# Two transformer layers with several attention kinds, pooling and an MLP

A Trainium2 kernel in raw Bass, and a series of changes to it. Each change is traced through the code, then its result is given.

For each of two layers the tensor engine turns `xres`, multiplies it by the input projection chunk by chunk into PSUM banks, runs the attention tasks, and then does the output projection and the MLP. Weights stream through a ring of `RING` units. Scalar makes the high part of each unit and Pool or vector the low part, and `products` sums three matmuls per step. Scalar empties the projection banks with `copy_in`, vector and Pool rotate the queries and keys, and the tensor engine transposes them through PSUM. Every order between engines comes from counted semaphores, most of whose targets `nth` offsets by layer.

## The inputs

The reference program's inputs, by name, type and shape:

~~~text
x: float32 [1, 512, 1024]
w_in: float32 [2, 1024, 2578]
lam_q1: float32 [2, 32]
lam_k1: float32 [2, 32]
lam_q2: float32 [2, 32]
lam_k2: float32 [2, 32]
subln_g: float32 [2, 64]
w_pool: float32 [2, 4, 64, 64]
pool_scale: float32 [2, 256]
cmp_pe_k: float32 [2, 32, 64]
cmp_pe_v: float32 [2, 32, 64]
w_cmp_k: float32 [2, 32, 64, 64]
w_cmp_v: float32 [2, 32, 64, 64]
w_out: float32 [2, 1024, 1024]
ln1_g: float32 [2, 1024]
ln1_b: float32 [2, 1024]
w_up: float32 [2, 1024, 4096]
w_down: float32 [2, 4096, 1024]
ln2_g: float32 [2, 1024]
ln2_b: float32 [2, 1024]
~~~

## The kernel

This version passes the check below. Parts that the changes do not touch are left out, as marked.

~~~python
from contextlib import ExitStack
import numpy as np
from concourse import mybir
F32 = mybir.dt.float32
F32R = mybir.dt.float32r
BF16 = mybir.dt.bfloat16
ALU = mybir.AluOpType
ACT = mybir.ActivationFunctionType
AX = mybir.AxisListType
P = 128
SEQ, D, DEPTH = 512, 1024, 2
TT = SEQ // P
KT = D // P
A_HEADS, A_DQ, DV = 6, 32, 64
C_HEADS, HG = 6, 3
N_IN = 2578
GATES = 18
WINDOWS = (2, 4, 8, 16)
N_CMP = 31
ALPHA = (2 * DEPTH) ** 0.25
LN_EPS, RMS_EPS = 1e-5, 1e-6
A_SCALE, C_SCALE = A_DQ ** -0.5, 64 ** -0.5
NEG = -1.0e30
O_VA, O_U, O_QC, O_KCM, O_VCM, O_KSL, O_VSL, O_KWI, O_VWI, O_G = (
    768, 1152, 1408, 1792, 1920, 2048, 2176, 2304, 2432, 2560)
T_QA, T_KA, T_VCM, T_U, T_QC, T_KCM, T_KSL, T_KWI, T_END = 0, 384, 768, 896, 1152, 1536, 1664, 1792, 1920
V_A, V_SL, V_WI, V_END = 0, 384, 512, 640
PIECES = ((0, 768, True, T_QA), (O_VA, 384, False, V_A), (O_U, 256, "boxes", 0),
          (O_QC, 384, "by_half", T_QC),
          (O_KCM, 128, True, T_KCM), (O_VCM, 128, True, T_VCM), (O_KSL, 128, True, T_KSL),
          (O_VSL, 128, False, V_SL), (O_KWI, 128, True, T_KWI), (O_VWI, 128, False, V_WI), (O_G, GATES, None, 0))
Q_KA, Q_VCM, Q_U, Q_QC, Q_KCM, Q_KSL, Q_KWI = 3, 6, 7, 9, 12, 13, 14
TURN_EARLY = ((12, 4), (6, 5), (0, 6), (3, 7)), ((1, 0), (4, 1), (2, 2), (5, 3))
N_MLP = 16
PARAMS = 20
M_POOL, M_C, M_A = 0, 2, 5
MLP = (("up", 0), ("up", 1), ("up", 2), ("up", 3), ("down", 0), ("down", 1), ("up", 4), ("up", 5),
       ("down", 2), ("down", 3), ("up", 6), ("up", 7), ("down", 4), ("down", 5), ("down", 6), ("down", 7))
IN_COLS = (((0, 384),), ((384, 384),), ((O_KCM, 256),), ((O_QC, 384),), ((O_VA, 384),), ((O_KSL, 128), (O_KWI, 128), (O_G, GATES)),
           ((O_U, 256), (O_VSL, 128), (O_VWI, 128)))
IN_CHUNKS = len(IN_COLS)
LAST = IN_CHUNKS - 1
U_IN, U_LAST, U_OUT, U_MLP = 0, 4 * LAST, 4 * IN_CHUNKS, 4 * IN_CHUNKS + 8
UNITS = U_MLP + 4 * N_MLP
RING = 4
TURN_BANK = (4, 0)
PARTS = ((0, 1), (2,), (3,))
BOTH = 6
PAIR = 2 * len(PARTS)
TASKS_A = 3 * PAIR
TILES_C = (((2, 0), (0, 0)), ((2, 1), (0, 1)), ((1, 0), (1, 1)), ((3, 0),), ((3, 1),))
PAIR_C = len(TILES_C)
TASKS = TASKS_A + 3 * PAIR_C
LAST_BANK, P_BANK = 4, 5
LAST_AT = {0: (0, 1), 1: (2,), 2: (3,), 3: (4,), 4: (5,), 5: (6,), 6: (7,), 7: (8,), 8: (9,), 9: (10,), 10: (11,), 11: (12,),
           12: (13, 14), 13: (15,)}
LAST_COPIED = {2: 0, 6: 1, 10: 2, 14: 3}
V_BANK = (7, 4)
OUT_SPLIT = (20, 25, 26, 30)
OUT_LOW = (22, 26, 27, 32)
SIDE = {2: (("compress", 0, 5), ("turn", 9, 6)), 4: (("turn", 10, 5), ("turn", 11, 6)), 6: (("cmp_scores", 0, 5), ("cmp_scores", 1, 6)),
# ... lines 62 to 64 left out
SIDES = sum(len(v) for v in SIDE.values())
SIDE_FIRST = {t: sum(len(SIDE[v]) for v in SIDE if v < t) for t in SIDE}
SIDE_END = {t: SIDE_FIRST[t] + len(SIDE[t]) for t in SIDE}
K_ID, K_BLK = 0, 128
K_ROPE = 256
ROPE_W = 16 + 32 + 16 + 32 + 32 + 64 + 32 + 64
R_CAQ, R_SAQ, R_CAK, R_SAK, R_CCK, R_SCK, R_CCQ, R_SCQ = 0, 16, 48, 64, 96, 128, 192, 224
BAND = P + 16
K_BAND = K_ROPE + TT * ROPE_W
K_FIRST = K_BAND + 4 * BAND
K_CM = K_FIRST + 4 * P
K_CB = K_CM + TT
K_LAM = K_CB + TT * 32
K_HALF = K_LAM + 2 * DEPTH
K_END = K_HALF + 1
K_MASK = K_END
# ... lines 81 to 127 left out
def turns(t):
    return t >= TASKS_A or t % 2 == 1
def turn_number(t):
    return t // 2 if t < TASKS_A else TASKS_A // 2 + t - TASKS_A
TURNS = turn_number(TASKS)
# ... lines 133 to 136 left out
PER_LAYER = dict(
# ... lines 138 to 150 left out
CHUNKS = [("in", c) for c in range(IN_CHUNKS)] + [("out", 0), ("out", 1)] + list(MLP)
def build(nc, x, w_in, lam_q1, lam_k1, lam_q2, lam_k2, subln_g, w_pool, pool_scale, cmp_pe_k, cmp_pe_v,
          w_cmp_k, w_cmp_v, w_out, ln1_g, ln1_b, w_up, w_down, ln2_g, ln2_b, consts, out):
    ctx = ExitStack()
    with ctx:
# ... lines 156 to 217 left out
        ps = ctx.enter_context(nc.psum_tensor("ps", [P, 8, 512], F32))
# ... lines 219 to 228 left out
        def turned_source(q, tt):
            kept, col = kept_of(q * P)
            return kept[:, tt, col:col + P]
        def sem(name):
            return ctx.enter_context(nc.semaphore(name))
# ... lines 234 to 236 left out
        def nth(name, layer, n):
            return layer * PER_LAYER[name] + n
# ... lines 239 to 329 left out
        def rotate(tensor_tensor, link, tt, parts):
            base = parts[0][0]
            flat = ktmp[:] if base >= T_KSL else tmp[:].rearrange("p a c -> p (a c)")
            kept, off = kept_of(base)
            off = base - off
            k = K_ROPE + ROPE_W * tt
            for col, heads, dim, _, sc in parts:
                w, half = heads * dim, dim // 2
                xv = kept[:, tt, col - off:col - off + w].rearrange("p (h a d) -> p h a d", a=2, d=half)
                tv = flat[:, col - base:col - base + w].rearrange("p (h a d) -> p h a d", a=2, d=half)
                for a in range(2):
                    s = kc[:, k + sc + a * half:k + sc + (a + 1) * half].unsqueeze(1).to_broadcast([P, heads, half])
                    last = tensor_tensor(tv[:, :, a, :], xv[:, :, 1 - a, :], s, ALU.mult)
            link(last)
            for col, heads, dim, cc, _ in parts:
                w, half = heads * dim, dim // 2
                c = kc[:, k + cc:k + cc + half].unsqueeze(1).to_broadcast([P, 2 * heads, half])
                xf = kept[:, tt, col - off:col - off + w].rearrange("p (h d) -> p h d", d=half)
                last = tensor_tensor(xf, xf, c, ALU.mult)
            link(last)
            total = sum(h * d for _, h, d, _, _ in parts)
            whole = kept[:, tt, base - off:base - off + total]
            return tensor_tensor(whole, whole, flat[:, 0:total], ALU.add)
        @block.sync
        def _(sp):
# ... lines 355 to 423 left out
            for tt in range(3):
                sp.wait_ge(s_out_last, tt + 1)
                sp.dma_start(out[0, tt * P:(tt + 1) * P, :], xres[:, tt]).then_inc(s_stored, 16)
            for half in range(2):
                sp.wait_ge(s_out_last, 4 + half)
                c = slice(512 * half, 512 * half + 512)
                sp.dma_start(out[0, 3 * P:4 * P, c], xres[:, 3, c]).then_inc(s_stored, 16)
            sp.wait_ge(s_stored, 16 * (TT + 1))
        @block.gpsimd
        def _(pool):
            chain = [0]
            def link(ins):
                ins.then_inc(s_chain_pool, 1)
                chain[0] += 1
                pool.wait_ge(s_chain_pool, chain[0])
            def split(layer, a, b):
                for u in range(a, b):
                    g = layer * UNITS + u
                    pool.wait_ge(s_hi_ready, nth("hi_ready", layer, u + 1))
                    if g >= RING:
                        pool.wait_ge(s_unit_used, g - RING + 1)
                    nc.gpsimd.tensor_tensor(unit_of(w_lo, u), unit_of(raw, u), unit_of(w_hi, u).bitcast(F32),
                                            ALU.subtract).then_inc(s_lo_ready, 1)
            def rstd_of(layer, ln):
                for tt in range(TT):
                    pool.wait_ge(s_stats, nth("stats", layer, TT * ln + tt + 1))
                    nc.gpsimd.tensor_tensor(rstd[:, tt:tt + 1], mv[:, tt, 1:2], kc[:, K_HALF:K_HALF + 1], ALU.pow) \
                        .then_inc(s_rstd, 1)
# ... lines 452 to 468 left out
            for layer in range(DEPTH):
                split(layer, 4, U_LAST - 2)
                pool.wait_ge(s_const_in, 32)
                pool.wait_ge(s_turned_act, nth("turned_act", layer, 2))
                pool.wait_ge(s_par_ready, nth("par_ready", layer, 1))
                pool.wait_ge(s_value_weights, nth("value_weights", layer, 16))
                link(rows_to_compress(1))
                split(layer, U_LAST - 2, U_LAST)
                link(rows_to_compress(0))
                nc.gpsimd.memset(ktmp[:, 0:1], 0.0).then_inc(s_cmp_rows, 1)
                split(layer, U_LAST, U_OUT)
                def rope_k(tt):
                    pool.wait_ge(s_in_copied, nth("in_copied", layer, TT * (LAST - 1) + tt + 1))
                    rotate(nc.gpsimd.tensor_tensor, link, tt, ((T_KSL, 4, 64, R_CCK, R_SCK),)).then_inc(s_roped_k, 1)
                    pool.wait_ge(s_roped_k, nth("roped_k", layer, tt + 1))
                def over24(a):
                    return cst[:, a, :].rearrange("p (i s) -> p i s", i=TT).unsqueeze(3).to_broadcast([P, TT, 6, 32])
                pool.wait_ge(s_cmp_rows, nth("cmp_rows", layer, 1))
                for tt in range(TT):
                    rope_k(tt)
                pool.wait_ge(s_cmp_max, nth("cmp_max", layer, 1))
                nc.gpsimd.tensor_tensor(cmp_s, cmp_s, over24(0), ALU.subtract).then_inc(s_cmp_shifted, 1)
                pool.wait_ge(s_cmp_factor, nth("cmp_factor", layer, 1))
                nc.gpsimd.tensor_tensor(cmp_s, cmp_s, over24(3), ALU.mult).then_inc(s_cmp_probs, 1)
                split(layer, U_OUT + 4, U_MLP + 2)
# ... lines 494 to 499 left out
        def _(pe):
            mm = nc.tensor.matmul
            def turn_half(layer, ln, half):
                tiles = (2 * half, 2 * half + 1)
                for tt in tiles:
                    if ln:
                        pe.wait_ge(s_x_normed, nth("x_normed", layer, tt + 1))
                    elif layer:
                        pe.wait_ge(s_x_normed, nth("x_normed", layer - 1, TT + tt + 1))
                    else:
                        pe.wait_ge(s_x_in[tt], 16)
                for c in range(KT // 2):
                    if c == 2 and not (half or ln or layer):
                        for n in range(2):
                            pe.wait_ge(s_x_rest[n], 16)
                    if half:
                        pe.wait_ge(s_xt_scaled, nth("xt_scaled", layer, 2 * KT * ln + 2 * c + 2))
                    for kt in (2 * c, 2 * c + 1):
                        for tt in tiles:
                            o = 256 * (kt % 2) + P * (tt % 2)
                            last = nc.tensor.transpose(ps[:, TURN_BANK[ln] + c, o:o + P], xres[:, tt, kt * P:(kt + 1) * P], ident)
                    last.then_inc(s_xt_turned, 1)
            def gemm_halves(layer, ln, s, bank):
                up = CHUNKS[s][0] == "up"
                for half in range(2):
# ... lines 525 to 530 left out
                    for k, some in steps:
                        u = 4 * s + k // 2
                        if k >= ready:
                            if half == 0 and k % 2 == 0:
                                pe.wait_ge(s_lo_ready, nth("lo_ready", layer, u + 1))
                                pe.wait_ge(s_hi_ready, nth("hi_ready", layer, u + 1))
                            pe.wait_ge(s_xt_ready, nth("xt_ready", layer, 2 * KT * ln + KT * half + k + 1))
                            ready = k + 1
# ... lines 539 to 545 left out
                        if half and k % 2:
                            last.then_inc(s_unit_used, 1)
                        if half == 0 and k == 4:
                            turn_half(layer, ln, 1)
            def products(s, k, b, bank, a_hi, a_lo, cols=slice(0, SEQ)):
                first, end = k == 0, k == KT - 1
                u = 4 * s + k // 2
                wh, wl = unit_of(w_hi, u)[:, k % 2, :], unit_of(w_lo, u)[:, k % 2, :]
                c = slice(b * P, (b + 1) * P)
                if CHUNKS[s][0] == "up":
                    o = ps[:, bank + b, cols]
                    mm(o, wl[:, c], a_hi[:, k, cols], start=first, stop=False)
                    mm(o, wh[:, c], a_hi[:, k, cols], start=False, stop=False)
                    return mm(o, wh[:, c], a_lo[:, k, cols], start=False, stop=end)
                o = ps[:, bank + b, 0:unit_width(u)]
                mm(o, a_lo[:, k, c], wh, start=first, stop=False)
                mm(o, a_hi[:, k, c], wh, start=False, stop=False)
                return mm(o, a_hi[:, k, c], wl, start=False, stop=end)
            def gemm(layer, s, bank, a_hi, a_lo, ready, units=range(4), by_bank=0, ahead=None, halfway=None, between=None):
                def unit_ready(q):
                    pe.wait_ge(s_lo_ready, nth("lo_ready", layer, 4 * s + q + 1))
                    pe.wait_ge(s_hi_ready, nth("hi_ready", layer, 4 * s + q + 1))
                for q in units:
                    if by_bank and q >= by_bank:
                        break
                    unit_ready(q)
                    for k in (2 * q, 2 * q + 1):
                        ready(k)
                        for b in range(4):
                            last = products(s, k, b, bank, a_hi, a_lo)
                    last.then_inc(s_unit_used, 1)
                    if q == 1 and halfway:
                        halfway()
                if by_bank:
                    for b in range(4):
                        for k in range(2 * by_bank, KT):
                            if b == 0:
                                if k % 2 == 0:
                                    unit_ready(k // 2)
                                ready(k)
                            last = products(s, k, b, bank, a_hi, a_lo)
                            if b == 3 and k % 2:
                                last.then_inc(s_unit_used, 1)
                            if b == 3 and k == 5 and ahead:
                                ahead()
                        if b < 3:
                            last.then_inc(s_bank_done, 1)
                        if b < 2 and between:
                            between(b)
# ... lines 595 to 645 left out
            def turn_p(layer, t):
                pe.wait_ge(s_probs, nth("probs", layer, t + 1))
                pe.wait_ge(s_p_copied, nth("p_copied", layer, turn_number(t)))
                if t == 1:
                    pe.wait_ge(s_in_copied, nth("in_copied", layer, TT * LAST))
                if t < TASKS_A and t - 1 in SIDE:
                    pe.wait_ge(s_side_emptied, nth("side_emptied", layer, SIDE_END[t - 1]))
                for hh in range(2):
                    for j in range(task_width(t) // P):
                        last = nc.tensor.transpose(ps[:, P_BANK + hh, j * P:(j + 1) * P], probs_of(t)[:, hh, j * P:(j + 1) * P], ident)
                last.then_inc(s_p_turned, 1)
            def values(layer, t):
                pair, tiles = task(t)
                pe.wait_ge(s_p_copied, nth("p_copied", layer, turn_number(t) + 1))
                turned = turned_of(t)
                if t < TASKS_A and t % PAIR == 1 and pair:
                    pe.wait_ge(s_oa_squared, nth("oa_squared", layer, pair))
                elif t == TASKS_A:
                    pe.wait_ge(s_in_copied, nth("in_copied", layer, TT * IN_CHUNKS))
                    pe.wait_ge(s_oa_squared, nth("oa_squared", layer, 3))
                elif t == TASKS_A + PAIR_C:
                    pe.wait_ge(s_side_emptied, nth("side_emptied", layer, SIDES))
                elif t == TASKS_A + 2 * PAIR_C:
                    pe.wait_ge(s_oc_mixed, nth("oc_mixed", layer, 1))
                if t < TASKS_A:
                    for _, i, m, n, at_ in tiles:
                        for j in range(i + 1):
                            for hh in range(2):
                                v = V_A + 64 * (2 * pair + hh)
                                last = mm(ps[64 * hh:64 * hh + 64, V_BANK[0], i * P:n], proj_v[:, j, v:v + 64],
                                          turned[:, hh, at_ + j * P:at_ + (j + 1) * P], start=j == 0, stop=j == i)
                else:
                    bank = V_BANK[pair % 2]
                    if (t - TASKS_A) % PAIR_C == 0:
                        for hh in range(2):
                            slot = 2 * pair + hh
                            b = 32 * (slot % 4)
                            mm(ps[64 * hh:64 * hh + 64, bank, :].rearrange("p (i q) -> p i q", i=TT), vcmp[b:b + 32, :],
                               cmp_pt[b:b + 32, :, slot // 4, :], start=True, stop=False, skip_group_check=True)
                    for _, i, m, n, at_ in tiles:
                        for j in range(i + 1):
                            for hh in range(2):
                                v = (V_WI if m else V_SL) + 64 * hh
                                last = mm(ps[64 * hh:64 * hh + 64, bank, i * P:n], proj_v[:, j, v:v + 64],
                                          turned[:, hh, at_ + j * P:at_ + (j + 1) * P], start=False,
                                          stop=m == 1 and j == i, skip_group_check=True)
                last.then_inc(s_pv, 1)
# ... lines 693 to 697 left out
            def side_step(layer, kind, c, bank):
# ... lines 699 to 737 left out
                else:
                    pe.wait_ge(s_cmp_probs, nth("cmp_probs", layer, 1))
                    pe.wait_ge(s_in_copied, nth("in_copied", layer, TT * IN_CHUNKS))
                    for i in range(2):
                        for m, rl in ((0, P), (1, 64)):
                            o = 256 * i + 128 * m
                            src = cmp_s[:, 2 * c + i, 4 * m:4 * m + rl // 32, :].rearrange("p s n -> p (s n)")
                            last = nc.tensor.transpose(ps[0:rl, bank, o:o + P], src, ident)
                last.then_inc(s_side_ready, 1)
            def turn_early(layer, n):
                pe.wait_ge(s_roped_a, nth("roped_a", layer, TT))
                if n == 0:
                    pe.wait_ge(s_roped_m, nth("roped_m", layer, TT))
                    pe.wait_ge(s_in_copied, nth("in_copied", layer, 4 * TT))
                else:
                    pe.wait_ge(s_in_copied, nth("in_copied", layer, 5 * TT))
                for q, bank in TURN_EARLY[n]:
                    for tt in range(TT):
                        last = nc.tensor.transpose(ps[:, bank, tt * P:(tt + 1) * P], turned_source(q, tt), ident)
                    last.then_inc(s_turned, 1)
            def last_chunk(layer, n):
                b, q = n // 4, n % 4
                if q == 0:
                    pe.wait_ge(s_in_copied, nth("in_copied", layer, TT * LAST + b if b else TT * (LAST - 1) + 1))
                for k in (2 * q, 2 * q + 1):
                    if b == 0 and k % 2 == 0:
                        pe.wait_ge(s_lo_ready, nth("lo_ready", layer, U_LAST + k // 2 + 1))
                        pe.wait_ge(s_hi_ready, nth("hi_ready", layer, U_LAST + k // 2 + 1))
                    last = products(LAST, k, b, LAST_BANK - b, xt_hi, xt_lo)
                    if b == 3 and k % 2:
                        last.then_inc(s_unit_used, 1)
                    elif k == KT - 1:
                        last.then_inc(s_last_done, 1)
            pe.wait_ge(s_ident_in, 16)
            for layer in range(DEPTH):
                if layer == 0:
                    turn_half(0, 0, 0)
                for k, s in enumerate(range(LAST)):
                    if k >= 2:
                        pe.wait_ge(s_in_copied, nth("in_copied", layer, TT * (k - 1)))
                    if k == 2:
                        pe.wait_ge(s_par_ready, nth("par_ready", layer, 1))
                    if k == LAST - 1:
                        pe.wait_ge(s_turned_act, nth("turned_act", layer, 2))
                        pe.wait_ge(s_turned_dve, nth("turned_dve", layer, 2))
                    def turn_parameters():
                        pe.wait_ge(s_params, nth("params", layer, PER_LAYER["params"]))
                        pe.wait_ge(s_xt_ready, nth("xt_ready", layer, 2 * KT))
                        pe.wait_ge(s_in_copied, nth("in_copied", layer, 1))
                        nc.tensor.transpose(ps[:, 0, 0:32], ln_raw[0:32, :], ident[0:32, 0:32])
                        for n in range(2):
                            last = nc.tensor.transpose(ps[:, 0, 32 + 32 * n:64 + 32 * n], pe_raw[0:32, n, :], ident[0:32, 0:32])
                        last.then_inc(s_par_turned, 1)
                    def first_scores(t):
                        if t == 0:
                            pe.wait_ge(s_masks, 1)
                            pe.wait_ge(s_turned_dve, nth("turned_dve", layer, 4))
                            pe.wait_ge(s_turned_act, nth("turned_act", layer, 4))
                            scores_of_both(layer, 0)
                    if k == 0:
                        gemm_halves(layer, 0, s, 0)
                    else:
                        gemm(layer, s, 4 * (k % 2), xt_hi, xt_lo, lambda kt: None, by_bank=2 if k == LAST - 1 else 0,
                             halfway=(lambda: turn_early(layer, k - 4)) if k >= 4 else turn_parameters if k == 1 else None,
                             between=first_scores if k == LAST - 1 else None)
                def mixed(k):
                    if k == M_POOL:
                        pe.wait_ge(s_pool_mixed, nth("pool_mixed", layer, 2))
                    elif k >= M_A:
                        pe.wait_ge(s_oa_mixed, nth("oa_mixed", layer, k - M_A + 1))
                    elif k >= M_C:
                        pe.wait_ge(s_oc_mixed, nth("oc_mixed", layer, k - M_C + 1))
                def first_of_out(layer, t):
                    pe.wait_ge(s_exped, nth("exped", layer, t + 1))
                    pe.wait_ge(s_lo_ready, nth("lo_ready", layer, U_OUT + 1))
                    pe.wait_ge(s_hi_ready, nth("hi_ready", layer, U_OUT + 1))
                    for k in range(2):
                        mixed(k)
                        for b in (2 * (t % 2), 2 * (t % 2) + 1):
                            last = products(IN_CHUNKS, k, b, 0, mt_hi, mt_lo)
                    if t == TASKS - 1:
                        last.then_inc(s_unit_used, 1)
                def second_of_out(layer, k):
                    pe.wait_ge(s_lo_ready, nth("lo_ready", layer, U_OUT + 2))
                    pe.wait_ge(s_hi_ready, nth("hi_ready", layer, U_OUT + 2))
                    mixed(k)
                    for b in range(4):
                        last = products(IN_CHUNKS, k, b, 0, mt_hi, mt_lo)
                    if k == 3:
                        last.then_inc(s_unit_used, 1)
                for t in range(TASKS):
                    if t < 2 * BOTH - 2 and t % 2:
                        scores_of_both(layer, t + 1)
                    for n in LAST_AT.get(t, ()):
                        last_chunk(layer, n)
                    if 2 * BOTH - 2 <= t < TASKS - 2:
                        scores(layer, t + 2)
                    if t >= TASKS - 2:
                        first_of_out(layer, t)
                    if t > TASKS_A:
                        values(layer, t - 1)
                        turn_p(layer, t)
                    else:
                        if turns(t):
                            turn_p(layer, t)
                        if t >= 1 and turns(t - 1):
                            values(layer, t - 1)
                    if t in SIDE:
                        side(layer, t)
                second_of_out(layer, 2)
                values(layer, TASKS - 1)
                second_of_out(layer, 3)
                gemm(layer, IN_CHUNKS, 0, mt_hi, mt_lo, mixed, (2, 3))
                gemm(layer, IN_CHUNKS + 1, 4, mt_hi, mt_lo, mixed, by_bank=2, ahead=lambda: turn_half(layer, 1, 0))
                for k in range(N_MLP):
                    kind, c = MLP[k]
                    if k >= 2:
                        pe.wait_ge(s_mlp_evac, nth("mlp_evac", layer, 4 * (k - 1)))
                    if k == 0:
                        gemm_halves(layer, 1, IN_CHUNKS + 2, 4)
                    elif kind == "up":
                        gemm(layer, IN_CHUNKS + 2 + k, 4 * ((k + 1) % 2), xt_hi, xt_lo, lambda kt: None)
                    else:
                        g = c // 2
                        a = (he_hi, he_lo) if g % 2 == 0 else (mt_hi, mt_lo)
                        gemm(layer, IN_CHUNKS + 2 + k, 4 * ((k + 1) % 2), *a,
                             lambda kt: pe.wait_ge(s_hid_ready, nth("hid_ready", layer, 8 * g + kt + 1)), by_bank=0 if k < N_MLP - 1 else 2 if layer < DEPTH - 1 else 1,
                             ahead=(lambda: turn_half(layer + 1, 0, 0)) if layer < DEPTH - 1 else None)
        @block.scalar
        def _(act):
            A = nc.scalar.activation
            done = [0]
            def split_to(layer, end):
                for u in range(done[0], min(end, UNITS)):
                    g = layer * UNITS + u
                    act.wait_ge(s_raw[u % RING], raw_landed(layer, u))
                    if g >= RING:
                        act.wait_ge(s_unit_used, g - RING + 1)
                    A(unit_of(w_hi, u), unit_of(raw, u), ACT.Copy).then_inc(s_hi_ready, 1)
                done[0] = max(done[0], min(end, UNITS))
            def scale_x(layer, ln, half, tiles=range(KT)):
                gi = 2 if ln == 0 else 0
                for kt in tiles:
                    s = 2 * KT * ln + KT * half + kt
                    act.wait_ge(s_xt_turned, nth("xt_turned", layer, KT * ln + 4 * half + kt // 2 + 1))
                    if KT * half + kt >= 4:
                        act.wait_ge(s_xt_ready, nth("xt_ready", layer, s - 3))
                    A(x_part(kt), ps[:, TURN_BANK[ln] + kt // 2, 256 * (kt % 2):256 * (kt % 2) + 256], ACT.Identity,
                      scale=lnp[:, gi, kt:kt + 1], bias=lnp[:, gi + 1, kt:kt + 1]).then_inc(s_xt_scaled, 1)
            def split_and_scale(layer, ln, u):
                split_to(layer, u + (2 if layer or ln else 1))
                scale_x(layer, ln, 0, (0, 1))
                if layer == 0 and ln == 0:
                    split_to(layer, 2)
                scale_x(layer, ln, 0, (2, 3))
                split_to(layer, u + 3)
                scale_x(layer, ln, 0, (4, 5))
                split_to(layer, u + 4)
                scale_x(layer, ln, 0, (6, 7))
                scale_x(layer, ln, 1)
            def copy_in(layer, k, b):
                bank = LAST_BANK if k == LAST else 4 * (k % 2) + b
                at_ = 0
                for c0, wide in IN_COLS[k]:
                    for o, n, turn, to in PIECES:
                        lo, hi = max(o, c0), min(o + n, c0 + wide)
                        if lo >= hi:
                            continue
                        from_ = ps[:, bank, at_ + lo - c0:at_ + hi - c0]
                        to += lo - o
                        if turn is None:
                            last = A(gates[:, b, :], from_, ACT.Exp, scale=-1.0)
                            continue
                        if turn == "boxes":
                            last = A(boxes[:, :, b, :], from_.rearrange("p (c d) -> p c d", c=2), ACT.Copy)
                            continue
                        kept, to = kept_of(to) if turn else (proj_v, to)
                        to = kept[:, b, to:to + hi - lo]
                        if turn == "by_half":
                            to = to.rearrange("p (j g d) -> p g j d", j=HG, g=2)
                            from_ = from_.rearrange("p (g j d) -> p g j d", j=HG, g=2)
                        last = A(to, from_, ACT.Copy)
                    at_ += wide
                last.then_inc(s_in_copied, 1)
            def copy_early(layer, n):
                act.wait_ge(s_turned, nth("turned", layer, n + 1))
                q, bank = TURN_EARLY[n // 4][n % 4]
                to = ka[:, q - Q_KA, :] if q < Q_VCM else kvcm[:, 0 if q == Q_KCM else 1, :]
                A(to, ps[:, bank, :], ACT.Copy).then_inc(s_turned_act, 1)
            act.dma_start(ident, consts[:, K_ID:K_ID + P]).then_inc(s_ident_in, 16)
            act.dma_start(xres[:, 1, 0:512], x[0, P:2 * P, 0:512]).then_inc(s_x_in[1], 16)
            act.dma_start(xres[:, 1, 512:D], x[0, P:2 * P, 512:D]).then_inc(s_x_rest[1], 16)
            act.wait_ge(s_ones, 1)
            A(rstd[:, 0:1], lams[:, 6:7], ACT.Copy)
            for layer in range(DEPTH):
                done[0] = 0
                split_and_scale(layer, 0, 0)
                act.wait_ge(s_const_in, 32)
                for n in range(1, U_LAST - 1):
                    if n == 6:
                        act.wait_ge(s_par_turned, nth("par_turned", layer, 1))
                        A(lnp[:].rearrange("p a k -> p (a k)"), ps[:, 0, 0:32], ACT.Copy)
                        A(pe_t[:].rearrange("p a l -> p (a l)"), ps[:, 0, 32:96], ACT.Copy).then_inc(s_par_ready, 1)
                    split_to(layer, n + RING)
                    if n == 18:
                        copy_early(layer, 0)
                        copy_early(layer, 1)
                        act.wait_ge(s_lam_dot, nth("lam_dot", layer, 1))
                        A(lams[:, 2:4], lams[:, 0:2], ACT.Exp).then_inc(s_lam_exp, 1)
                    if n >= 4 and n % 4 < 2:
                        act.wait_ge(s_unit_used, nth("unit_used", layer, n // 4 * 4))
                        copy_in(layer, n // 4 - 1, 2 * (n % 4))
                        copy_in(layer, n // 4 - 1, 2 * (n % 4) + 1)
                copy_early(layer, 5)
                copy_early(layer, 7)
                def side(t):
# ... lines 954 to 957 left out
                def side_step(kind, c, b):
# ... lines 959 to 973 left out
                    last.then_inc(s_side_emptied, 1)
                def exps(t):
                    act.wait_ge(s_negmax, nth("negmax", layer, t + 1))
                    if t == 2:
                        act.wait_ge(s_cmp_rows, nth("cmp_rows", layer, 1))
                    if 3 <= t < TASKS_A and t % 2:
                        act.wait_ge(s_probs, nth("probs", layer, t - 1))
                    elif 3 <= t < TASKS_A:
                        act.wait_ge(s_p_turned, nth("p_turned", layer, turn_number(t - 3) + 1))
                    elif t >= TASKS_A + 2:
                        act.wait_ge(s_p_turned, nth("p_turned", layer, turn_number(t - 2) + 1))
                    for a, _, _, n, at_ in task(t)[1]:
                        for hh in range(2):
                            last = A(probs_of(t)[:, hh, at_:at_ + n], ps[:, 2 * (t % 2) + hh, at_:at_ + n], ACT.Exp,
                                     bias=negmax[:, t % 2, a, hh:hh + 1], accum_out=sums[:, t % 4, a, hh:hh + 1])
                    last.then_inc(s_exped, 1)
                def copy_p(t):
                    n, turn = task_width(t), turn_number(t)
                    act.wait_ge(s_p_turned, nth("p_turned", layer, turn + 1))
                    if turn >= 2:
                        act.wait_ge(s_pv, nth("pv", layer, turn - 1))
                    A(turned_of(t)[:, :, 0:n], ps[:, P_BANK:P_BANK + 2, 0:n], ACT.Copy).then_inc(s_p_copied, 1)
                def oc_high(pair):
                    act.wait_ge(s_pv, nth("pv", layer, turn_number(TASKS_A + PAIR_C * (pair + 1))))
                    A(mt_hi[:, M_C + pair], ps[:, V_BANK[pair % 2], :], ACT.Copy).then_inc(s_oc_hi, 1)
                for b in range(3):
                    act.wait_ge(s_bank_done, nth("bank_done", layer, b + 1))
                    copy_in(layer, LAST - 1, b)
                    if b == 0:
                        exps(0)
                        exps(1)
                split_to(layer, U_OUT - 1)
                act.wait_ge(s_unit_used, nth("unit_used", layer, U_LAST))
                copy_in(layer, LAST - 1, 3)
                split_to(layer, U_OUT)
                for t in range(TASKS):
                    if t >= 2:
                        exps(t)
                    if t == 10:
                        act.wait_ge(s_cmp_shifted, nth("cmp_shifted", layer, 1))
                        by_tile = cmp_s.rearrange("p i s n -> p i (s n)")
                        A(by_tile, by_tile, ACT.Exp).then_inc(s_cmp_exp, 1)
                    if t and turns(t - 1):
                        copy_p(t - 1)
                    if t in OUT_SPLIT:
                        split_to(layer, U_OUT + OUT_SPLIT.index(t) + 1)
                    if t in LAST_COPIED:
                        b = LAST_COPIED[t]
                        if b < 3:
                            act.wait_ge(s_last_done, nth("last_done", layer, b + 1))
                        else:
                            act.wait_ge(s_unit_used, nth("unit_used", layer, U_OUT))
                        copy_in(layer, LAST, b)
                    if t - 1 in SIDE:
# ... lines 1028 to 1033 left out
                    if t in (23, 24):
                        act.wait_ge(s_side_emptied, nth("side_emptied", layer, SIDE_END[t - 2]))
                        A(mt_hi[:, M_POOL + t - 23], pooled[:, t - 23], ACT.Copy).then_inc(s_pool_hi, 1)
                    if t in (TASKS_A + PAIR_C + 1, TASKS_A + 2 * PAIR_C + 1):
                        oc_high((t - TASKS_A) // PAIR_C - 1)
# ... lines 1039 to 1046 left out
                for c in range(3):
                    act.wait_ge(s_oa_normed, nth("oa_normed", layer, c + 1))
                    A(mt_hi[:, M_A + c], oa[:, c], ACT.Copy).then_inc(s_oa_hi, 1)
                act.wait_ge(s_oa_mixed, nth("oa_mixed", layer, 3))
                for n, a in enumerate((ln1_g, ln1_b)):
                    act.dma_start(rows[:, n], a[layer:layer + 1, :].to_broadcast([P, D])).then_inc(s_rows, 16)
                split_and_scale(layer, 1, U_MLP)
                for k in range(N_MLP):
# ... lines 1055 to 1059 left out
                    for b in range(4):
                        split_to(layer, U_MLP + 4 * k + b + RING)
                        if kind == "up":
                            g, f = c // 2, 4 * (c % 2) + b
                            if g >= 2 and f == 0:
                                used = U_MLP + 4 * (MLP.index(("down", 2 * (g - 2) + 1)) + 1)
                                act.wait_ge(s_unit_used, nth("unit_used", layer, used))
                            act.wait_ge(s_mlp_evac, nth("mlp_evac", layer, 4 * (k - 1) + b + 1))
                            A((mt_hi if g % 2 else he_hi)[:, f], tmp[:, f % 2], ACT.Copy).then_inc(s_hid_hi, 1)
        @block.vector
        def _(dve):
            V = nc.vector
# ... lines 1072 to 1076 left out
            def split_x(layer, ln, half, tiles=range(KT)):
                cols = slice(256 * half, 256 * half + 256)
                for kt in tiles:
                    dve.wait_ge(s_xt_scaled, nth("xt_scaled", layer, 2 * KT * ln + KT * half + kt + 1))
                    link(V.tensor_copy(xt_hi[:, kt, cols], x_part(kt)))
                    V.tensor_tensor(xt_lo[:, kt, cols], x_part(kt), xt_hi[:, kt, cols].bitcast(F32), ALU.subtract) \
                        .then_inc(s_xt_ready, 1)
            def low_unit(layer, u):
                g = layer * UNITS + u
                if g:
                    dve.wait_ge(s_lo_ready, nth("lo_ready", layer, u))
                dve.wait_ge(s_hi_ready, nth("hi_ready", layer, u + 1))
                if g >= RING:
                    dve.wait_ge(s_unit_used, g - RING + 1)
                V.tensor_tensor(unit_of(w_lo, u), unit_of(raw, u), unit_of(w_hi, u).bitcast(F32), ALU.subtract) \
                    .then_inc(s_lo_ready, 1)
# ... lines 1093 to 1107 left out
            def finish_rows(layer, ln, add):
# ... lines 1109 to 1120 left out
                def scale_and_shift(tt, parts=1):
# ... lines 1122 to 1124 left out
                    for c in range(0, D, n):
                        xs = xres[:, tt, c:c + n]
                        V.scalar_tensor_tensor(xs, xs, rstd[:, tt:tt + 1], rows[:, 1, c:c + n], ALU.mult, ALU.add).then_inc(s_out_last, 1)
                if final:
                    for tt in range(TT):
# ... lines 1130 to 1156 left out
            V.memset(lnp[:, 2, :], 1.0)
            V.memset(lnp[:, 3, :], 0.0).then_inc(s_ones, 1)
            for layer in range(DEPTH):
                if layer == 0:
# ... lines 1161 to 1169 left out
                if layer == 0:
                    dve.wait_ge(s_const_in, 32)
                    dve.wait_ge(s_ident_in, 16)
                    V.tensor_copy(ident16[:], ident)
                    V.tensor_copy(mask16[:].rearrange("p b c -> p (b c)"), rows[:, 0, 0:4 * P]).then_inc(s_masks, 1)
# ... lines 1175 to 1184 left out
                V.tensor_scalar(subg[:, 1:2], subg[:, 0:1], kc[:, K_LAM + 2 * layer + 1:K_LAM + 2 * layer + 2], None, ALU.mult)
                dve.wait_ge(s_in_copied, nth("in_copied", layer, 2 * TT))
                for tt in range(TT):
                    rotate(V.tensor_tensor, link, tt, ((T_QA, 12, 32, R_CAQ, R_SAQ), (T_KA, 12, 32, R_CAK, R_SAK))).then_inc(s_roped_a, 1)
                    dve.wait_ge(s_roped_a, nth("roped_a", layer, tt + 1))
                dve.wait_ge(s_in_copied, nth("in_copied", layer, 3 * TT))
                for tt in range(TT):
                    rotate(V.tensor_tensor, link, tt, ((T_KCM, 2, 64, R_CCK, R_SCK),)).then_inc(s_roped_m, 1)
                    dve.wait_ge(s_roped_m, nth("roped_m", layer, tt + 1))
                dve.wait_ge(s_in_copied, nth("in_copied", layer, 4 * TT))
                def copy_early(n):
                    q, bank = TURN_EARLY[n // 4][n % 4]
                    dve.wait_ge(s_turned, nth("turned", layer, n + 1))
                    V.tensor_copy(qa[q][:] if q < Q_KA else ka[:, q - Q_KA, :], ps[:, bank, :]).then_inc(s_turned_dve, 1)
                for tt in range(TT):
                    if tt == TT - 1:
                        copy_early(2)
                        copy_early(3)
# ... lines 1203 to 1239 left out
                def weights(t):
                    pair, tiles = task(t)
                    s, na, now = t % 2, len(tiles), probs_of(t)
                    dve.wait_ge(s_exped, nth("exped", layer, t + 1))
                    link(V.reciprocal(recs[:, s, 0:na, :], sums[:, t % 4, 0:na, :]))
                    second = t < TASKS_A and t % 2
# ... lines 1246 to 1377 left out
INPUTS = ("x", "w_in", "lam_q1", "lam_k1", "lam_q2", "lam_k2", "subln_g", "w_pool", "pool_scale", "cmp_pe_k",
          "cmp_pe_v", "w_cmp_k", "w_cmp_v", "w_out", "ln1_g", "ln1_b", "w_up", "w_down", "ln2_g", "ln2_b")
def kernel(**inputs):
# ... lines 1381 to 1384 left out
    for name in INPUTS + ("consts",):
        a = np.ascontiguousarray(shape_constants() if name == "consts" else inputs[name])
        arrays[f"in_{name}"] = a
        args.append(nc.dram_tensor(f"in_{name}", a.shape, mybir.dt.from_np(a.dtype), kind="ExternalInput").ap())
    args.append(nc.dram_tensor("out_x", (1, SEQ, D), F32, kind="ExternalOutput").ap())
# ... lines 1390 to 1393 left out
~~~

## The check

Each version is built for the chip and then run in the instruction-level simulator with its race detector on. The run must end, and the outputs must be finite and agree with the reference within bounds. A version can fail by a data race (a PSUM bank conflict among them), a semaphore race, a deadlock, NaN or inf, wrong values, a read of memory that it has not written, or a refusal by the build. The simulator fills memory that was never written with NaN and refuses most reads of bytes that still belong to an earlier tile.

## Change 1, to the kernel above

~~~diff
--- before.py
+++ after.py
@@ -30,16 +30,17 @@
           (O_KCM, 128, True, T_KCM), (O_VCM, 128, True, T_VCM), (O_KSL, 128, True, T_KSL),
           (O_VSL, 128, False, V_SL), (O_KWI, 128, True, T_KWI), (O_VWI, 128, False, V_WI), (O_G, GATES, None, 0))
 Q_KA, Q_VCM, Q_U, Q_QC, Q_KCM, Q_KSL, Q_KWI = 3, 6, 7, 9, 12, 13, 14
-TURN_EARLY = ((12, 4), (6, 5), (0, 6), (3, 7)), ((1, 0), (4, 1), (2, 2), (5, 3))
+TURN_EARLY = (12, 0), (6, 1), (0, 2), (3, 3), (1, 0), (4, 1), (2, 2), (5, 3)
 N_MLP = 16
 PARAMS = 20
 M_POOL, M_C, M_A = 0, 2, 5
 MLP = (("up", 0), ("up", 1), ("up", 2), ("up", 3), ("down", 0), ("down", 1), ("up", 4), ("up", 5),
        ("down", 2), ("down", 3), ("up", 6), ("up", 7), ("down", 4), ("down", 5), ("down", 6), ("down", 7))
-IN_COLS = (((0, 384),), ((384, 384),), ((O_KCM, 256),), ((O_QC, 384),), ((O_VA, 384),), ((O_KSL, 128), (O_KWI, 128), (O_G, GATES)),
+IN_COLS = (((0, 384),), ((384, 384),), ((O_KCM, 384), (O_KWI, 128)), ((O_QC, 384), (O_G, GATES)), ((O_VA, 384),),
            ((O_U, 256), (O_VSL, 128), (O_VWI, 128)))
 IN_CHUNKS = len(IN_COLS)
 LAST = IN_CHUNKS - 1
+IN_BANK = (0, 4, 0, 4, 4)
 U_IN, U_LAST, U_OUT, U_MLP = 0, 4 * LAST, 4 * IN_CHUNKS, 4 * IN_CHUNKS + 8
 UNITS = U_MLP + 4 * N_MLP
 RING = 4
@@ -744,14 +745,16 @@
                             src = cmp_s[:, 2 * c + i, 4 * m:4 * m + rl // 32, :].rearrange("p s n -> p (s n)")
                             last = nc.tensor.transpose(ps[0:rl, bank, o:o + P], src, ident)
                 last.then_inc(s_side_ready, 1)
-            def turn_early(layer, n):
-                pe.wait_ge(s_roped_a, nth("roped_a", layer, TT))
-                if n == 0:
+            def turn_early(layer, first, end):
+                if first == 0:
                     pe.wait_ge(s_roped_m, nth("roped_m", layer, TT))
-                    pe.wait_ge(s_in_copied, nth("in_copied", layer, 4 * TT))
+                    pe.wait_ge(s_in_copied, nth("in_copied", layer, 3 * TT))
+                elif first == 2:
+                    pe.wait_ge(s_roped_a, nth("roped_a", layer, TT))
+                    pe.wait_ge(s_turned_act, nth("turned_act", layer, 2))
                 else:
-                    pe.wait_ge(s_in_copied, nth("in_copied", layer, 5 * TT))
-                for q, bank in TURN_EARLY[n]:
+                    pe.wait_ge(s_turned_dve, nth("turned_dve", layer, 2))
+                for q, bank in TURN_EARLY[first:end]:
                     for tt in range(TT):
                         last = nc.tensor.transpose(ps[:, bank, tt * P:(tt + 1) * P], turned_source(q, tt), ident)
                     last.then_inc(s_turned, 1)
@@ -778,8 +781,8 @@
                     if k == 2:
                         pe.wait_ge(s_par_ready, nth("par_ready", layer, 1))
                     if k == LAST - 1:
-                        pe.wait_ge(s_turned_act, nth("turned_act", layer, 2))
-                        pe.wait_ge(s_turned_dve, nth("turned_dve", layer, 2))
+                        turn_early(layer, 2, 6)
+                        pe.wait_ge(s_in_copied, nth("in_copied", layer, TT * k))
                     def turn_parameters():
                         pe.wait_ge(s_params, nth("params", layer, PER_LAYER["params"]))
                         pe.wait_ge(s_xt_ready, nth("xt_ready", layer, 2 * KT))
@@ -797,8 +800,9 @@
                     if k == 0:
                         gemm_halves(layer, 0, s, 0)
                     else:
-                        gemm(layer, s, 4 * (k % 2), xt_hi, xt_lo, lambda kt: None, by_bank=2 if k == LAST - 1 else 0,
-                             halfway=(lambda: turn_early(layer, k - 4)) if k >= 4 else turn_parameters if k == 1 else None,
+                        halves = {LAST - 2: (0, 2), LAST - 1: (6, 8)}
+                        gemm(layer, s, IN_BANK[k], xt_hi, xt_lo, lambda kt: None, by_bank=2 if k == LAST - 1 else 0,
+                             halfway=(lambda: turn_early(layer, *halves[k])) if k in halves else turn_parameters if k == 1 else None,
                              between=first_scores if k == LAST - 1 else None)
                 def mixed(k):
                     if k == M_POOL:
@@ -896,7 +900,7 @@
                 scale_x(layer, ln, 0, (6, 7))
                 scale_x(layer, ln, 1)
             def copy_in(layer, k, b):
-                bank = LAST_BANK if k == LAST else 4 * (k % 2) + b
+                bank = LAST_BANK if k == LAST else IN_BANK[k] + b
                 at_ = 0
                 for c0, wide in IN_COLS[k]:
                     for o, n, turn, to in PIECES:
@@ -921,7 +925,7 @@
                 last.then_inc(s_in_copied, 1)
             def copy_early(layer, n):
                 act.wait_ge(s_turned, nth("turned", layer, n + 1))
-                q, bank = TURN_EARLY[n // 4][n % 4]
+                q, bank = TURN_EARLY[n]
                 to = ka[:, q - Q_KA, :] if q < Q_VCM else kvcm[:, 0 if q == Q_KCM else 1, :]
                 A(to, ps[:, bank, :], ACT.Copy).then_inc(s_turned_act, 1)
             act.dma_start(ident, consts[:, K_ID:K_ID + P]).then_inc(s_ident_in, 16)
@@ -938,13 +942,18 @@
                         act.wait_ge(s_par_turned, nth("par_turned", layer, 1))
                         A(lnp[:].rearrange("p a k -> p (a k)"), ps[:, 0, 0:32], ACT.Copy)
                         A(pe_t[:].rearrange("p a l -> p (a l)"), ps[:, 0, 32:96], ACT.Copy).then_inc(s_par_ready, 1)
+                    if n == U_LAST - 4:
+                        act.wait_ge(s_unit_used, nth("unit_used", layer, n))
+                        for b in range(TT):
+                            copy_in(layer, n // 4 - 1, b)
                     split_to(layer, n + RING)
-                    if n == 18:
+                    if n == 14:
                         copy_early(layer, 0)
                         copy_early(layer, 1)
+                    if n == 18:
                         act.wait_ge(s_lam_dot, nth("lam_dot", layer, 1))
                         A(lams[:, 2:4], lams[:, 0:2], ACT.Exp).then_inc(s_lam_exp, 1)
-                    if n >= 4 and n % 4 < 2:
+                    if 4 <= n < U_LAST - 4 and n % 4 < 2:
                         act.wait_ge(s_unit_used, nth("unit_used", layer, n // 4 * 4))
                         copy_in(layer, n // 4 - 1, 2 * (n % 4))
                         copy_in(layer, n // 4 - 1, 2 * (n % 4) + 1)
@@ -1193,7 +1202,7 @@
                     dve.wait_ge(s_roped_m, nth("roped_m", layer, tt + 1))
                 dve.wait_ge(s_in_copied, nth("in_copied", layer, 4 * TT))
                 def copy_early(n):
-                    q, bank = TURN_EARLY[n // 4][n % 4]
+                    q, bank = TURN_EARLY[n]
                     dve.wait_ge(s_turned, nth("turned", layer, n + 1))
                     V.tensor_copy(qa[q][:] if q < Q_KA else ka[:, q - Q_KA, :], ps[:, bank, :]).then_inc(s_turned_dve, 1)
                 for tt in range(TT):
~~~

The change packs the input projection into six chunks, places them by `IN_BANK`, and splits `turn_early` into three ranges with new banks and waits. Two things are to be checked: whether each bank that `turn_early` or `gemm` writes has first been emptied by its reader, and whether the scalar order of `split_to`, `copy_early` and `copy_in` lets every `s_turned` and `s_in_copied` wait be met.

`IN_BANK` puts chunks 0 to 4 in the groups starting at banks 0, 4, 0, 4, 4, and `copy_in` reads the same table. Chunk 2 waits for `s_in_copied` 4 and `s_par_ready`, chunk 3 for 8, chunk 4 for the added 16. `turn_early(layer, 0, 2)` fills banks 0 and 1 after 12, with chunk 2 copied out. `turn_early(layer, 2, 6)` fills 2, 3, 0, 1: the 12 covers 2 and 3, and `s_turned_act` 2 covers scalar's reads of 0 and 1. Turns 6 and 7 refill 2 and 3 after `s_turned_dve` 2, vector's two copies. Each bank is empty when written.

On scalar, chunk 2 is copied at `n` 12 and 13. At `n == 14`, unit 17 waits for `s_unit_used` 14, which unit 13 gives just before `halfway()` issues the first two turns; these need only the 12 copies and vector's rotation of the `T_KCM` columns. At `n == 16` the four copies of chunk 3 reach 16 before unit 20 waits for `s_unit_used` 17. `copy_early(layer, 5)` and `copy_early(layer, 7)` need `s_turned` 6 and 8, given by turns issued just before chunk 4 and halfway through it. Every wait is met.

Verdict: it passes the check.

Result: the version passed the check.

## Change 2, on top of change 1

~~~diff
--- before.py
+++ after.py
@@ -479,7 +479,7 @@
                 nc.gpsimd.memset(ktmp[:, 0:1], 0.0).then_inc(s_cmp_rows, 1)
                 split(layer, U_LAST, U_OUT)
                 def rope_k(tt):
-                    pool.wait_ge(s_in_copied, nth("in_copied", layer, TT * (LAST - 1) + tt + 1))
+                    pool.wait_ge(s_in_copied, nth("in_copied", layer, TT * 2 + tt + 1))
                     rotate(nc.gpsimd.tensor_tensor, link, tt, ((T_KSL, 4, 64, R_CCK, R_SCK),)).then_inc(s_roped_k, 1)
                     pool.wait_ge(s_roped_k, nth("roped_k", layer, tt + 1))
                 def over24(a):
~~~

The change lowers the `s_in_copied` count that `rope_k` waits for on the Pool engine, from tiles of chunk `LAST - 1` to tiles of chunk 2. Two things are to be checked: whether chunk 2 supplies all the `T_KSL` and `T_KWI` columns that `rotate` reads, and whether no other instruction uses `ktmp` or those columns while the rotation may run.

In the version it starts from, `IN_COLS[2]` is `((O_KCM, 384), (O_KWI, 128))`. Input columns 1792 to 2175 include `O_KSL` at 2048, so this chunk writes `T_KSL` and `T_KWI`, that is 1664 to 1919. `rotate` takes four heads of 64 from 1664, the same 256 columns. Chunks 0 and 1 raise `s_in_copied` to 8, and each tile of chunk 2 adds one with its last piece, so `TT * 2 + tt + 1` names tile `tt`. Chunk 2 supplies everything.

Before `rope_k`, Pool runs `split(layer, U_LAST, U_OUT)`, whose unit 23 waits for `s_hi_ready` 24. Scalar splits that unit in `split_to(layer, U_OUT)`, issued after `copy_in(layer, LAST - 1, 3)`, and the Trainium skill's PSUM page calls scalar's queue strict FIFO. The rotation therefore starts after the old counts 17 to 20 as well, so the lower number opens no earlier window. The `memset` of `ktmp` is awaited through `s_cmp_rows`. Vector's printed rotations use `tmp` and end at column 1663, and `TURN_EARLY` turns neither 13 nor 14. `link` and `s_roped_k` order the rotation's own steps.

Verdict: it passes the check.

Result: the version passed the check.

## Change 3, on top of change 2

~~~diff
--- before.py
+++ after.py
@@ -953,7 +953,7 @@
                     if n == 18:
                         act.wait_ge(s_lam_dot, nth("lam_dot", layer, 1))
                         A(lams[:, 2:4], lams[:, 0:2], ACT.Exp).then_inc(s_lam_exp, 1)
-                    if 4 <= n < U_LAST - 4 and n % 4 < 2:
+                    if n >= 4 and n % 4 < 2:
                         act.wait_ge(s_unit_used, nth("unit_used", layer, n // 4 * 4))
                         copy_in(layer, n // 4 - 1, 2 * (n % 4))
                         copy_in(layer, n // 4 - 1, 2 * (n % 4) + 1)
~~~

The change widens the condition for the regular `copy_in` calls in the scalar loop, so that it also covers `n` from `U_LAST - 4` on. Two things are to be checked: whether `s_in_copied` rises by exactly `TT` for each chunk, as its waits assume, and whether banks 4 to 7 still hold chunk 3 whenever `copy_in` reads them for it.

The block `if n == U_LAST - 4:` copies all four tiles of chunk 3 at `n == 16`, which takes `s_in_copied` from 12 to 16. Under `n >= 4` the regular calls at `n` 16 and 17 also compute `n // 4 - 1` as 3, and copy tiles 0, 1 and then 2, 3 again. Chunk 3 adds 8, and 20 is reached with nothing of chunk 4 copied, so the waits for 17 and `TT * LAST` stop guarding chunk 4.

The first added instruction is the repeated tile 0, from bank 4 into the same `"by_half"` columns at `T_QC`. Since the first copy, scalar has waited only for unit 19's data and for `s_unit_used` 16, a count that preceded the first copy. None of these waits shows scalar that copy's completion, so two writes of the same bytes are unordered. This is met before any wrong count is used.

Banks 4 to 7 fail too. Before the copies at `n == 17`, unit 20 waits for `s_unit_used` 17, so unit 16 has already overwritten them with chunk 4. A chip would store wrong queries in tiles 2 and 3.

Verdict: it fails with a data race.

Result: the version failed with a data race.

~~~text
RaceCondition: Single-core race (core 0)
WRITE(proj_b_73) without proper synchronization with prior op WRITE(proj_b_73) which is Activation instruction #68, but this WRITE is only synchronized with Activation instructions through #63.
Prior Instruction I-9095 : ACT Activation wait:S[unit_used]>=16 out=[dt.float32@proj_b_73_set+384:[[3584, 128], [64, 2], [128, 3], [1, 64]]] in=[dt.float32@ps_set+2048:[[4096, 128], [1, 384]], 0, 1, 0] func=ActivationFunctionType.Copy 
Current Instruction I-9107 : ACT Activation wait:S[unit_used]>=16 out=[dt.float32@proj_b_73_set+384:[[3584, 128], [64, 2], [128, 3], [1, 64]]] in=[dt.float32@ps_set+2048:[[4096, 128], [1, 384]], 0, 1, 0] func=ActivationFunctionType.Copy 
~~~

## Change 4, to the kernel above

~~~diff
--- before.py
+++ after.py
@@ -934,10 +934,10 @@
                 split_and_scale(layer, 0, 0)
                 act.wait_ge(s_const_in, 32)
                 for n in range(1, U_LAST - 1):
-                    if n == 6:
+                    if n == 4:
                         act.wait_ge(s_par_turned, nth("par_turned", layer, 1))
-                        A(lnp[:].rearrange("p a k -> p (a k)"), ps[:, 0, 0:32], ACT.Copy)
-                        A(pe_t[:].rearrange("p a l -> p (a l)"), ps[:, 0, 32:96], ACT.Copy).then_inc(s_par_ready, 1)
+                        A(lnp[:].rearrange("p a k -> p (a k)"), ps[:, 4, 0:32], ACT.Copy)
+                        A(pe_t[:].rearrange("p a l -> p (a l)"), ps[:, 4, 32:96], ACT.Copy).then_inc(s_par_ready, 1)
                     split_to(layer, n + RING)
                     if n == 18:
                         copy_early(layer, 0)
@@ -1001,22 +1001,22 @@
                     copy_in(layer, LAST - 1, b)
                     if b == 0:
                         exps(0)
-                        exps(1)
                 split_to(layer, U_OUT - 1)
                 act.wait_ge(s_unit_used, nth("unit_used", layer, U_LAST))
                 copy_in(layer, LAST - 1, 3)
+                exps(1)
                 split_to(layer, U_OUT)
                 for t in range(TASKS):
                     if t >= 2:
                         exps(t)
+                    if t in OUT_SPLIT:
+                        split_to(layer, U_OUT + OUT_SPLIT.index(t) + 1)
                     if t == 10:
                         act.wait_ge(s_cmp_shifted, nth("cmp_shifted", layer, 1))
                         by_tile = cmp_s.rearrange("p i s n -> p i (s n)")
                         A(by_tile, by_tile, ACT.Exp).then_inc(s_cmp_exp, 1)
                     if t and turns(t - 1):
                         copy_p(t - 1)
-                    if t in OUT_SPLIT:
-                        split_to(layer, U_OUT + OUT_SPLIT.index(t) + 1)
                     if t in LAST_COPIED:
                         b = LAST_COPIED[t]
                         if b < 3:
~~~

The change makes the scalar engine take the turned parameters at `n == 4` from bank 4, and moves `exps(1)` and the `OUT_SPLIT` splits. Two things are to be checked: whether the `s_in_copied` count that `turn_parameters` awaits is reached before scalar blocks on `s_par_turned`, and whether the bank read into `lnp` and `pe_t` is the one `turn_parameters` writes.

`turn_parameters` runs halfway through chunk 1 and, before its transposes into bank 0, does `pe.wait_ge(s_in_copied, nth("in_copied", layer, 1))`, which waits until tile 0 of chunk 0 has left that bank. Scalar's first `copy_in` is guarded by `n >= 4` and stands at the end of the iteration. The block under `n == 4` stands at the head of that same iteration, so scalar reaches the wait on `s_par_turned` with `s_in_copied` at 0.

The circle closes in layer 0. Scalar waits for `s_par_turned` 1; the tensor engine raises it only after transposes that wait for `s_in_copied` 1; the copy that would raise that count is behind scalar's wait. Vector, which needs `2 * TT`, 8 copies, before its first rotation, is held as well.

The bank is a second fault: `turn_parameters` writes `ps[:, 0, 0:32]` and the columns up to 96, while scalar now reads `ps[:, 4, 0:32]`, where chunk 1's tile 0 is being summed. Those copies follow the wait, so they never issue. The moved `exps(1)` and `OUT_SPLIT` lines come later still.

Verdict: it deadlocks.

Result: the version deadlocked.

~~~text
DeadlockException: Deadlock detected!
simulate(): machine quiescent with 25 timeline(s) still parked — deadlock:
  core 0 I-10959: parked on SemWait { wait: SyncWait { sync_type: semaphore, id: 132, ant_name: Some("in_copied"), wait_mode: sem_ge_imm, wait_value: Some(8), wait_reg: None }, receive_overhead_ns: 7 }
  core 0 I-10960: parked on DeviceAcquire { device: Engine { engine: DVE, component: WAIT_STAGE }, role: OTHER, parts: DeviceParts { mask: 65535, mode: 0 } }
  core 0 I-10961: parked on DeviceAcquire { device: Engine { engine: DVE, component: WAIT_STAGE }, role: OTHER, parts: DeviceParts { mask: 65535, mode: 0 } }
  core 0 I-10962: parked on DeviceAcquire { device: Engine { engine: DVE, component: WAIT_STAGE }, role: OTHER, parts: DeviceParts { mask: 65535, mode: 0 } }
[cut]
~~~

## Change 5, on top of change 2

~~~diff
--- before.py
+++ after.py
@@ -900,7 +900,7 @@
                 scale_x(layer, ln, 0, (6, 7))
                 scale_x(layer, ln, 1)
             def copy_in(layer, k, b):
-                bank = LAST_BANK if k == LAST else IN_BANK[k] + b
+                bank = LAST_BANK if k == LAST else 4 * (k % 2) + b
                 at_ = 0
                 for c0, wide in IN_COLS[k]:
                     for o, n, turn, to in PIECES:
~~~

The change makes `copy_in` compute its PSUM bank from the parity of `k` in place of `IN_BANK[k]`, with `LAST` still using `LAST_BANK`. Two things are to be checked: whether for every chunk `copy_in` reads the banks into which `gemm` put that chunk, and whether the `s_in_copied` waits before `last_chunk` and `turn_p` still cover the reads of the banks those overwrite.

For chunks 0 to 3 the parity gives starting banks 0, 4, 0, 4, equal to `IN_BANK`. For chunk 4, `gemm` writes from `IN_BANK[4]`, banks 4 to 7, while `4 * (k % 2) + b` makes scalar read banks 0 to 3. Bank 0 then holds `TURN_EARLY[4]`, `(1, 0)`; its `q` is below `Q_KA`, the case in which vector's `copy_early` reads the bank into `qa`.

Scalar's copy of tile 0 waits for `s_bank_done` 1. The tensor engine raises it before `first_scores`, and only there waits for `s_turned_dve` 4. Until then it has waited for 2, vector's copies from banks 2 and 3. So nothing orders vector's read of bank 0 against scalar's. The Trainium skill's PSUM page says that two engines on one bank and quadrant at once collide, reads included.

`last_chunk` waits for 17 and `turn_p` for `TT * LAST`, 20. The counts still arrive, but they now mark reads of banks 0 to 3, so chunk 4 would be overwritten in banks 4 to 6 without ever being read. That second fault comes later: the collision is at chunk 4's first copy.

Verdict: it fails with a data race.

Result: the version failed with a data race.

~~~text
PsumBankConflict: PSUM bank conflict (core 0): Activation READ(ps) and the earlier DVE READ(ps) both use PSUM bank 0, partitions 0-31, and nothing orders them: the earlier instruction is DVE instruction #113 and engine Activation is only synchronized with DVE instructions through #106. Two engines may not access one 2048-byte PSUM bank within the same 32-partition quadrant at the same time, reads included and whether or not their bytes overlap (here partitions 0-127 on DVE and 0-127 on Activation): the bank is one single-ported RAM per partition and the hardware does not arbitrate. On trn2 the NEFF runs to completion and NRT reports TRAINIUM_NC_ERROR_TYPE_PSUM_COLLISION (NRT_EXEC_COMPLETED_WITH_ERR, code 1004), a colliding read can return corrupted data and a colliding Activation or DVE write is mostly dropped; measured for every pairing of a PE write, an Activation read or write and a DVE read or write in one block, clean across quadrants and across banks. Order the two with a semaphore wait, or put them on different banks. (neuron-cc's scheduler fences such pairs, in a pass concourse does not run; Tile serializes the accesses to each PSUM bank.)
[cut]
~~~

## Change 6, to the kernel above

~~~diff
--- before.py
+++ after.py
@@ -478,7 +478,7 @@
                 nc.gpsimd.memset(ktmp[:, 0:1], 0.0).then_inc(s_cmp_rows, 1)
                 split(layer, U_LAST, U_OUT)
                 def rope_k(tt):
-                    pool.wait_ge(s_in_copied, nth("in_copied", layer, TT * (LAST - 1) + tt + 1))
+                    pool.wait_ge(s_in_copied, nth("in_copied", layer, TT * 2 + tt + 1))
                     rotate(nc.gpsimd.tensor_tensor, link, tt, ((T_KSL, 4, 64, R_CCK, R_SCK),)).then_inc(s_roped_k, 1)
                     pool.wait_ge(s_roped_k, nth("roped_k", layer, tt + 1))
                 def over24(a):
~~~

The change lowers the `s_in_copied` count that `rope_k` waits for on the Pool engine to tiles of chunk 2, while `IN_COLS` stays as it was. Two things are to be checked: whether the `T_KSL` and `T_KWI` columns are written before `rotate` reads them, and whether the `s_hi_ready` waits in `split(layer, U_LAST, U_OUT)` order `rope_k` after all `copy_in(layer, LAST - 1, b)` calls.

`IN_COLS[5]` holds `(O_KSL, 128), (O_KWI, 128)` and `LAST` is 6, so scalar writes the `T_KSL` and `T_KWI` columns in `copy_in(layer, LAST - 1, b)`, raising `s_in_copied` to 21 through 24. The new counts, 9 to 12, mark the tiles of chunk 2, which holds only `O_KCM` and `O_VCM`. This wait no longer shows that the columns exist, so the order must come from the other place.

Pool issues `rope_k` after `split(layer, U_LAST, U_OUT)`, units 24 to 27, and unit 27 waits for `s_hi_ready` 28. Scalar's loop ends at `n` 22 with `split_to` up to unit 25. Then come tiles 0 to 2 of chunk 5, unit 26 from `split_to(layer, U_OUT - 1)`, tile 3, and only then unit 27 from `split_to(layer, U_OUT)`.

The Trainium skill's PSUM page states that scalar's queue is strict FIFO and that an attached increment fires on completion. Count 28 thus follows all four copies, and Pool passes that wait before it rotates. `nth` shifts both counts alike in layer 1. The columns are written before `rotate` reads them.

Verdict: it passes the check.

Result: the version passed the check.
